# A change to a kernel

A Trainium2 kernel in raw Bass. Each change is traced through the code before it is run; then its result is given, and at the end why.

## The inputs

From the reference program:

~~~python
D_MODEL = 1024
BATCH = 1
SEQ = 512
DEPTH = 2
ATT_HEADS = 8
ATT_KV_HEADS = 2
HEAD_DIM = 64
IDX_HEADS = 8
IDX_DIM = 64
TOPK_MAX = 256
Q_BLOCK = 128
ROPE_THETA = 10000.0
RWKV_HEADS = 4
RWKV_HEAD = 64
RWKV_DECAY_LORA = 32
RWKV_A_LORA = 32
RWKV_MV_LORA = 32
RWKV_GATE_LORA = 64
RWKV_GN_EPS = 64e-5
GDN_HEADS = 4
GDN_HEAD = 64
GDN_CONV = 4
GDN_CHUNK = 64
D_FF = 2816
NORM_EPS = 1e-6
ATT_W = ATT_HEADS * HEAD_DIM
KV_W = ATT_KV_HEADS * HEAD_DIM
RWKV_W = RWKV_HEADS * RWKV_HEAD
GDN_W = GDN_HEADS * GDN_HEAD
MIX_W = ATT_W + RWKV_W + GDN_W
ATT_SPLITS = (ATT_W, KV_W, KV_W, IDX_HEADS * IDX_DIM, IDX_DIM, IDX_HEADS)
RWKV_SPLITS = (RWKV_W, RWKV_W, RWKV_W, RWKV_DECAY_LORA, RWKV_A_LORA, RWKV_GATE_LORA)
GDN_SPLITS = (GDN_W, GDN_W, GDN_W, GDN_W, GDN_HEADS, GDN_HEADS)
RWKV_IN = sum(RWKV_SPLITS)
GROUP_SPLITS = (sum(ATT_SPLITS), RWKV_IN, sum(GDN_SPLITS))
IN_W = sum(GROUP_SPLITS)
GRID_W = 64
CTX_LEN = 256
N_EVEN = (DEPTH + 1) // 2
N_ODD = DEPTH // 2
def setup_inputs(seed=0):
    out = dict(first_inputs(seed))
    for name, value in second_inputs(seed + 1).items():
        if name != "x":
            out[name + "_2"] = value
    return out
def setup_inputs(seed=0):
    import zlib
    import numpy as np
    out = dict(_drawn_inputs(seed))
    spreads = {}
    factors = {'att_q_norm': 8.0,
     'att_k_norm': 8.0,
     'rwkv_a0': 3.08,
     'rwkv_gn_w': 5.625,
     'rwkv_gn_b': 5.206,
     'rwkv_v0': 8.0,
     'rwkv_v_down': 7.233,
     'rwkv_v_up': 7.099,
     'gdn_o_norm': 4.679,
     'ctx_2': 6.401,
     'ada_b_2': 2.751,
     'norm1_g_2': 2.783,
     'norm2_g_2': 4.311,
     'q_norm_g_2': 8.0,
     'kv_norm_g_2': 8.0,
     'q_gain_2': 8.0,
     'k_gain_2': 8.0}
    for name, (base, spread) in spreads.items():
        noise = np.random.default_rng([zlib.crc32(name.encode()), seed]).standard_normal(out[name].shape)
        drawn = base * np.exp(spread * noise) if base else spread * noise
        out[name] = __import__('jax').numpy.asarray(drawn.astype(out[name].dtype))
    for name, factor in factors.items():
        out[name] = (out[name] * factor).astype(out[name].dtype)
    return out
~~~

## The kernel

This version passes the check below. Parts that the changes do not touch are left out, as marked.

~~~python
from contextlib import ExitStack
import numpy as np
import concourse.bass as bass
from concourse import mybir
P = 128
T = 512
D = 1024
KD = D // P
FF = 2816
NF = FF // P
DEPTH = 2
TB = T // P
CTX = 256
TK = T + CTX
HD = 64
QKD = 96
NORM_EPS = 1e-6
RING = 4
FFN_ORDER = (7, 4, 5, 6, 0, 1, 2, 3)
TILE = 1024
# ... lines 21 to 34 left out
BASE = {}
N_TILES = 0
for _name, _n in PHASES:
    BASE[_name] = N_TILES
# ... lines 39 to 45 left out
ADA_PER_FFN = ADA_TILES // 4
# ... lines 47 to 74 left out
EPS_NORM, EPS_L2, EPS_GN, EPS_ONE = range(4)
# ... lines 76 to 82 left out
def build_program(nc, io, out):
    run = [n for n, _ in PHASES]
    stream_tiles = N_SLOTS
    with ExitStack() as ctx:
        def sb(name, shape, dt=F32):
            return ctx.enter_context(nc.sbuf_tensor(name, shape, dt))
        S = {}
# ... lines 90 to 115 left out
        with nc.sbuf_tensor("w_raw", [P, RING, TILE], F32) as w_raw:
            pass
        w_lo = sb("w_lo", [P, RING, TILE], F32R)
        with nc.sbuf_tensor("core_mem", [P, 16, T], F32) as core_mem:
            pass
        h_hi = sb("h_hi", [P, KD, T], F32R)
        h_lo = sb("h_lo", [P, KD, T], F32R)
        with ExitStack() as ffn_scope:
            a_hi = ffn_scope.enter_context(nc.sbuf_tensor("a_hi", [P, NF, T], F32R))
            a_lo = ffn_scope.enter_context(nc.sbuf_tensor("a_lo", [P, NF, T], F32R))
            ada_raw = ffn_scope.enter_context(nc.sbuf_tensor("ada_raw", [P, 2, TILE], F32))
        with ExitStack() as mla_scope:
            def rounded(name, shape):
                return mla_scope.enter_context(nc.sbuf_tensor(name, shape, F32R))
# ... lines 130 to 138 left out
        mem = sb("mem", [P, 48, T])
        ps = ctx.enter_context(nc.psum_tensor("ps", [P, 8, T], F32))
        def const(name, lo=0, n=P):
            return consts[:, CONST_AT[name] + lo:CONST_AT[name] + lo + n]
        def param(name, c=0, n=1):
            return params[:, PARAM_AT[name] + c:PARAM_AT[name] + c + n]
# ... lines 145 to 152 left out
        RW_AT, CONV_AT = 12 * T, 20 * T
        rw = flat[:, RW_AT:RW_AT + 7 * (T + 1)].rearrange("p (c t) -> p c t", t=T + 1)
        cv = flat[:, CONV_AT:CONV_AT + 6 * (T + 3)].rearrange("p (c t) -> p c t", t=T + 3)
        U_KI, U_QI, U_K, U_Q, U_V, U_MISC = 0, 2, 6, 7, 1, 11
        U_Z, U_Y = 27, 29
# ... lines 158 to 166 left out
        U_QG, U_KG, U_BONUS, U_DELTA, U_NORMED = 33, 9, 35, 0, 2
# ... lines 168 to 185 left out
        HALF = T // 2
# ... lines 187 to 206 left out
            p = tile - FIRST_INDEX_TILE
            return p if 0 <= p < len(INDEX_PAIRS) else None
        FROM_LAST = (KD - 1, *range(KD - 1))
        RAW_NEXT = {"ffn0": "att_in0", "mix_out0": "ffn1", "ffn1": "ffn2", "ffn2": "att_in1", "mix_out1": "ffn3", "ffn4": "dft_group"}
        RAW = {after: name for name, after in RAW_NEXT.items()}
# ... lines 212 to 218 stand in the diff
            return FFN_ORDER if RAW[name].startswith("ffn") else tuple(range(KD))
        def raw_gain(name, k):
            if name == "dft_group":
                return gmod[:, 1, k:k + 1]
            n = int(name[-1])
            return param("ffn_g" if name.startswith("ffn") else "mix_g", KD * n + k)
# ... lines 225 to 230 stand in the diff
        SHIFT_PAIR = 2
        def fold_banks(p):
            return ((4, 5), (6, 1), (2, 3))[p % 3]
        def last_pair(p):
            return p == len(FOLD_PAIRS) - 1
        def folds(p):
            return [mem[:, 40 + 2 * (p % 2) + part, :] for part in range(2)]
# ... lines 238 to 303 left out
        def ada_col(layer, part, k, which=0):
            q = (6 * layer + part) * KD + k
            return ada[:, which, q:q + 1]
        def ada_cols(layer, part, which=0):
# ... lines 308 to 310 left out
        w_loaded = [ctx.enter_context(nc.semaphore(f"w_loaded{s}")) for s in range(RING)]
        ada_loaded = [ctx.enter_context(nc.semaphore(f"ada_loaded{s}")) for s in range(2)]
        sem("basics_loaded", "consts_loaded", "w_hi_ready", "w_lo_ready", "w_used", "out_stored")
        sem("sq_ready", "ss_ready", "std_ready", "rtok_ready", "rstd_ready", "hf_ready", "h_hi_ready", "h_ready", "x_ready")
# ... lines 315 to 319 left out
        sem("proj_out", "rot_ready", "roped", "head_sq", "head_sum", "head_std", "head_inv", "head_spread", "head_done")
# ... lines 321 to 328 left out
        sem("mean_ready", "centred")
# ... lines 330 to 335 left out
        def _(sp):
            first, last = 2 * P, CONST_AT["eps"]
            half = KD // 2
            x_t = io["x_t"].rearrange("(k p) t -> p k t", p=P)
            sp.dma_start(x[:, 0:half, :], x_t[:, 0:half, :]).then_inc(x_loaded[0], 16)
            sp.dma_start(consts[:, 0:first], io["consts"][:, 0:first]).then_inc(S["basics_loaded"], 16)
            levels, merge = CONST_AT["levels"], CONST_AT["levels"] + SMALL_LEVEL * P
            sp.dma_start(consts[:, last:levels], io["consts"][:, last:levels]).then_inc(S["basics_loaded"], 16)
            sp.dma_start(params[:, :], io["params"]).then_inc(S["basics_loaded"], 16)
            sp.dma_start(x[:, half:, :], x_t[:, half:, :]).then_inc(x_loaded[1], 16)
            for s in range(RING):
                sp.dma_start(w_raw[:, s, :], io["tiles"][s]).then_inc(w_loaded[s], 16)
            sp.dma_start(consts[:, first:last], io["consts"][:, first:last]).then_inc(S["consts_loaded"], 16)
            sp.dma_start(consts[:, levels:], io["consts"][:, merge:merge + P]).then_inc(S["consts_loaded"], 16)
            sp.dma_start(lora[:, :, :], io["lora"].rearrange("l p n -> p l n")).then_inc(S["consts_loaded"], 16)
            sp.dma_start(v_down[:, :, :], io["v_down"].rearrange("(c p) n -> p c n", p=P)).then_inc(S["consts_loaded"], 16)
            sp.dma_start(v_up[:, :], io["v_up"]).then_inc(S["consts_loaded"], 16)
            base = BASE["mla_in"]
            reordered = [base + p for p in range(len(MLA_ORDER)) if MLA_ORDER[p] != p]
            def load_tile(t, skipped=0):
                sp.wait_ge(S["w_used"], t + 1 - RING)
                tile = base + MLA_ORDER[t - base] if t in reordered else t + skipped
                sp.dma_start(w_raw[:, t % RING, :], io["tiles"][tile]).then_inc(w_loaded[t % RING], 16)
            def load_tiles(start, stop, skipped=0):
                whole = range(-(-start // RING), stop // RING)
                for t in range(start, RING * whole.start):
                    load_tile(t, skipped)
                with sp.Fori(whole.start, whole.stop) as i:
                    for r in range(RING):
                        sp.wait_ge(S["w_used"], RING * i + (r + 1 - RING))
                        sp.dma_start(w_raw[:, r, :], io["tiles"][RING * i + (r + skipped)]).then_inc(w_loaded[r], 16)
                for t in range(RING * whole.stop, stop):
                    load_tile(t, skipped)
            def spread_gates(l):
                sp.wait_ge(S["beta_ready"], l + 1)
                sp.dma_start(gates[0], mem[ROW_B:ROW_B + 4, U_MISC, :]).then_inc(S["gates_moved"], 16)
                sp.wait_ge(S["gates_moved"], 32 * l + 16)
                sp.wait_ge(S["bonus_sum"], l + 1)
                for h in range(4):
                    sp.dma_start(core_mem[HD * (h % 2):HD * (h % 2) + HD, R_SQ + h // 2, :], gates[0, h].partition_broadcast(HD)).then_inc(S["beta_spread"], 16)
                sp.wait_ge(S["g_ready"], l + 1)
                sp.dma_start(gates[1], soft).then_inc(S["gates_moved"], 16)
                sp.wait_ge(S["gates_moved"], 32 * l + 32)
                sp.wait_ge(S["bonus_taken"], l + 1)
                for h in range(4):
                    sp.dma_start(sil[HD * (h % 2):HD * (h % 2) + HD, h // 2, :], gates[1, h].partition_broadcast(HD)).then_inc(S["g_spread"], 16)
# ... lines 382 to 393 stand in the diff
            sines = BASE["dft_time"] + 1
            load_tiles(reordered[-1] + 1, sines)
            load_tile(sines, 1)
            load_tiles(sines + 1, stream_tiles, SKIPPED["dft_time"])
            sp.wait_ge(S["x_ready"], KD * sum(n.startswith("ffn") or n.endswith("_out") or "mix_out" in n for n in run))
            sp.dma_start(out.rearrange("(k p) t -> p k t", p=P), x[:, :, :]).then_inc(S["out_stored"], 16)
            sp.wait_ge(S["vf_moved"], 16)
            sp.wait_ge(S["out_stored"], 16)
        @block.gpsimd
        def _(pool):
            def low_part(s, count):
                pool.wait_ge(S["w_hi_ready"], count)
                nc.gpsimd.tensor_tensor(w_lo[:, s, :], w_raw[:, s, :], w_hi[:, s, :].bitcast(F32),
                                        ALU.subtract).then_inc(S["w_lo_ready"], 1)
# ... lines 408 to 418 left out
            pool.wait_ge(S["w_used"], BASE["dft_group"])
            pool.wait_ge(S["w_lo_ready"], cosines + 2)
# ... lines 421 to 426 left out
        def _(act):
            seen = {}
            def due(name, n=1):
                seen[name] = seen.get(name, 0) + n
                return seen[name]
# ... lines 432 to 434 left out
            def round_tile(t, i=None, step=RING):
                if i is None and t >= stream_tiles:
                    return
                turn = t // RING + 1
                act.wait_ge(w_loaded[t % RING], 16 * turn if i is None else 16 * i + 16 * turn)
                nc.scalar.activation(w_hi[:, t % RING, :], w_raw[:, t % RING, :], ACT.Copy).then_inc(S["w_hi_ready"], 1)
            def square_x(n, k, updates):
                if updates:
                    act.wait_ge(S["x_ready"], KD * (updates - 1) + n + 1)
                else:
                    act.wait_ge(x_loaded[k // (KD // 2)], 16)
                norms = seen.get("norms", 0)
                if n == 0 and norms:
                    act.wait_ge(S["ss_ready"], norms)
                if n > len(squares):
                    act.wait_ge(S["sq_added"], (KD - 2) * norms + n - len(squares))
                nc.scalar.activation(square_slot(n), x[:, k, :], ACT.Square).then_inc(S["sq_ready"], 1)
            def load_sqrt():
                link(nc.scalar.activation(unused[:, :], eps(EPS_ONE), ACT.Sqrt))
            def load_silu():
                link(nc.scalar.activation(unused[:, :], eps(EPS_ONE), ACT.Silu))
            def raise_raw(name, k):
                nc.scalar.activation(raw_parts(name)[0][:, k, :], x[:, k, :], ACT.Copy, scale=raw_gain(name, k)).then_inc(S["raw_hi"], 1)
            def norm_raw(name, updates):
                order, base = raw_order(name), BASE[name]
                early, todo = seen.pop("early"), order[seen.pop("raw_early"):]
# ... lines 461 to 465 left out
                nc.scalar.activation(rtok[:, :], ps[:, 7, 0:TB], ACT.Sqrt, scale=1.0 / D, bias=eps(EPS_NORM)).then_inc(S["std_ready"], 1)
                for t in seen.pop("late_tiles"):
# ... lines 468 to 493 left out
                for t in seen.pop("late_tiles"):
                    round_tile(t)
                round_h(range(KD), shift)
            def round_out(base, updates, after=None):
                load_sqrt()
                for k in range(KD - 1):
                    square_x(k, k, updates + 1)
                    if after:
                        raise_raw(after, k)
                    round_tile(base + k + 4)
                seen["raw_early"] = KD - 1
                seen["early"] = KD - 1
                seen["late_tiles"] = [base + KD - 1 + 4]
            def round_h(chunks, shift=None):
                for n, k in enumerate(chunks):
                    act.wait_ge(S["hf_ready"], due("hf_ready"))
                    if shift is None:
                        ins = nc.scalar.activation(h_hi[:, k, :], sil[:, n % 2, :], ACT.Copy)
                    else:
                        ins = nc.scalar.activation(h_hi[:, k, :], sil[:, n % 2, :], ACT.Identity, bias=shift(k))
                    ins.then_inc(S["h_hi_ready"], 1)
# ... lines 515 to 581 left out
                seen["late_tiles"] = [down + NF - 2 + 4, down + NF - 1 + 4]
            act.wait_ge(S["basics_loaded"], 48)
            seen["late_tiles"] = range(2, RING)
            def head_roots(bank, chunks, scale, which_eps):
                act.wait_ge(S["head_sum"], due("head_sum"))
                n = 2 * TB * chunks
                nc.scalar.activation(head_tok[:, 0:n], ps[:, bank, 0:n], ACT.Sqrt, scale=scale, bias=eps(which_eps)).then_inc(S["head_std"], 1)
            def attention(l, order, updates):
# ... lines 590 to 638 left out
                def meanwhile(i):
# ... lines 640 to 677 left out
                    if i == 31:
                        act.wait_ge(S["conv_ready"], l + 1)
                        nc.scalar.activation(mem[:, U_QG:U_QG + 2, :], core_mem[:, G_CONV:G_CONV + 2, :], ACT.Silu)
                        nc.scalar.activation(mem[:, U_KG:U_KG + 2, :], core_mem[:, G_CONV + 2:G_CONV + 4, :], ACT.Silu).then_inc(S["act_order"], 1)
                        act.wait_ge(S["act_order"], due("act_order"))
                        for at, unit in ((0, U_QG), (2, U_KG)):
                            nc.scalar.activation(mem[:, U_NORMED + at:U_NORMED + at + 2, :], mem[:, unit:unit + 2, :], ACT.Square).then_inc(S["head_sq"], 1)
# ... lines 685 to 689 left out
                for j in range(N_PAIRS + 1):
                    for i in (2 * j - 2, 2 * j - 1) if j else ():
# ... lines 692 to 695 left out
                        nc.scalar.activation(core_mem[:, S_PT + i % 2, 0:w], ps[:, 4 + i % 2, 0:w], ACT.Copy).then_inc(S["pt_out"], 1)
# ... lines 697 to 705 left out
            def factors_out():
                act.wait_ge(S["ot_ready"], due("ot"))
                nc.scalar.activation(core_mem[:, S_OUT, :], ps[:, 4, :], ACT.Copy).then_inc(S["o_factor"], 1)
            def turn_out(dest):
                n = due("turned")
                act.wait_ge(S["turned"], n)
                nc.scalar.activation(dest, ps[:, turn_bank(n), :], ACT.Copy).then_inc(S["turned_out"], 1)
            def recurrences(l, updates):
# ... lines 714 to 727 left out
                post(l, updates)
            def spread_diagonal(l, n):
                act.wait_ge(S["diagonal_ready"], TB * l + n + 1)
                for q in range(4):
                    columns = all_heads(inv_t_units(n))[:, :, 32 * q:32 * q + 32]
                    ins = nc.scalar.activation(columns, C_M32, ACT.Copy, scale=QUARTER[:, q:q + 1])
                ins.then_inc(S["diagonal_spread"], 1)
            def core_step(l, n):
                b = TB * l + n
                def take_products(lev, w):
                    for g in range(2):
                        act.wait_ge(S["t1_ready"], merge_turn(b, lev, g) + 1)
                        nc.scalar.activation(core_mem[:, C_T1 + g, 0:w], ps[:, 2 + g, 0:w], ACT.Copy).then_inc(S["t1_out"], 1)
# ... lines 741 to 746 stand in the diff
                if n < TB:
                    for g in range(2):
                        act.wait_ge(S["dx_ready"], merge_turn(b, 5, g) + 1)
                        inv, inv_t = (heads(u[:, g, :]) for u in (inv_units(n), inv_t_units(n)))
                        half_heads = lambda at: ps[:, 4 + g, at:at + HALF].rearrange("p (h t) -> p h t", h=4)
                        for q in range(2):
                            low, odd, compact_rows = slice(64 * q, 64 * q + 32), slice(64 * q + 32, 64 * q + 64), slice(32 * q, 32 * q + 32)
                            nc.scalar.activation(inv[odd, :, low], half_heads(0)[odd, :, compact_rows], ACT.Copy)
                            ins = nc.scalar.activation(inv_t[low, :, odd], half_heads(HALF)[compact_rows, :, compact_rows], ACT.Copy)
                        ins.then_inc(S["merged32"], 1)
                    take_products(6, HALF)
                if n:
                    act.wait_ge(S["u_ready"], b)
                    nc.scalar.activation(C_U, ps[:, 0, :], ACT.Copy).then_inc(S["u_out"], 1)
                if n < TB:
                    for g in range(2):
                        act.wait_ge(S["dx_ready"], merge_turn(b, 6, g) + 1)
                        inv_t = heads(inv_t_units(n)[:, g, :])
                        nc.scalar.activation(inv_t[0:HD, :, HD:P], ps[0:HD, 4 + g, HALF:T].rearrange("p (h t) -> p h t", h=4), ACT.Copy).then_inc(S["merged64"], 1)
                if n + 1 < TB:
                    spread_diagonal(l, n + 1)
                if n:
                    act.wait_ge(S["y_ready"], b)
                    at = (n - 1) * P
                    by_pair = lambda first: ps[:, first:first + 5:4, 0:P]
                    nc.scalar.activation(rw[:, 0:2, 1 + at:1 + at + P], by_pair(2), ACT.Copy)
                    nc.scalar.activation(mem[:, 37:39, blk(n - 1)], by_pair(3), ACT.Copy).then_inc(S["y_out"], 1)
            def post(l, updates):
                act.wait_ge(S["y_out"], TB * (l + 1))
# ... lines 776 to 788 stand in the diff
                    act.wait_ge(S["x_ready"], KD * updates)
                    act.dma_start(ctx_x, io["ctx_t"].rearrange("(k p) t -> p k t", p=P)).then_inc(S["ctx_loaded"], 16)
                    act.dma_start(consts2, io["consts_2"]).then_inc(S["consts_loaded"], 16)
                norm_x(order, updates, load_ctx, lambda k: ada_col(0, 0, k))
                act.wait_ge(S["ctx_loaded"], 16)
                nc.scalar.activation(ctx_sq, ctx_x, ACT.Square).then_inc(S["ctx_sq"], 1)
                def latent(m):
                    bank, ctx_bank = LATENT_BANKS[m]
                    if m < 3:
                        nc.scalar.activation(cq_hi[:, m, :], ps[:, bank, :], ACT.Copy, scale=param("mla_qn", m))
                        nc.scalar.activation(mem2[:, CQ_STD + m, :], ps[:, bank, :], ACT.Square).then_inc(S["lat_taken"], 1)
                    elif m < 5:
                        for part, source in ((slice(0, T), ps[:, bank, :]), (slice(T, TK), ps[:, ctx_bank, 0:CTX])):
                            nc.scalar.activation(ckv_hi[:, m - 3, part], source, ACT.Copy, scale=param("mla_kvn", m - 3))
                            ins = nc.scalar.activation(ckv_sq[:, m - 3, part], source, ACT.Square)
                        ins.then_inc(S["lat_taken"], 1)
                    else:
                        nc.scalar.activation(kpe[PE_ROWS, 0:T], ps[PE_ROWS, bank, :], ACT.Copy)
                        nc.scalar.activation(kpe[PE_ROWS, T:TK], ps[PE_ROWS, ctx_bank, 0:CTX], ACT.Copy).then_inc(S["lat_taken"], 1)
                for p, m in enumerate(MLA_ORDER):
                    act.wait_ge(S["w_used"], base + p + 1)
                    if m < 6:
                        latent(m)
                    elif m % 3 == 0:
# ... lines 813 to 815 left out
                        nc.scalar.activation(mem2[:, j % 2, :], ps[:, 0, :], ACT.Copy).then_inc(S["c_out"], 1)
                    if p == 2:
                        act.wait_ge(S["ctx_sum"], 1)
                        nc.scalar.activation(mem2[:, CTX_STD, 0:CTX], ps[:, 6, 0:CTX], ACT.Sqrt, scale=1.0 / D, bias=eps(EPS_NORM)).then_inc(S["ctx_std"], 1)
                    if p == 3:
                        act.wait_ge(S["ctx_f"], 1)
                        nc.scalar.activation(hc_hi[:, :, :], ctx_x, ACT.Copy).then_inc(S["ctx_hi"], 1)
# ... lines 823 to 830 left out
                def norm_unit(u):
                    if u in UNITS_LAST:
                        act.wait_ge(S["w_used"], base + UNITS_LAST[u])
# ... lines 834 to 842 left out
                def turned_out(u):
                    for x, turn in enumerate(turns(u)):
# ... lines 845 to 850 left out
                        nc.scalar.activation(out, heads(ps[0:QKD, 4 + turn % 4, :]), ACT.Copy, scale=gain).then_inc(S["qk_out"], 1)
                act.wait_ge(S["lat_inv"], 1)
                act.wait_ge(S["tables_ready"], 1)
                for u in range(QK_UNITS + V_UNITS):
                    if u < QK_UNITS:
                        norm_unit(u)
                    else:
                        n = u - QK_UNITS
                        if u in UNITS_LAST:
                            act.wait_ge(S["w_used"], base + UNITS_LAST[u])
                        else:
                            act.wait_ge(S["vtok_ready"], units_before(u, QK_UNITS))
                        nc.scalar.activation(vtok[:, n, :], ps[:, latent_bank(u), :], ACT.Copy, scale=lat_factor[:, TB + n:TB + n + 1]).then_inc(S["vtok_out"], 1)
# ... lines 864 to 884 left out
            def mla_outputs_out():
                t = due("ot") - 1
                act.wait_ge(S["ot_ready"], t + 1)
                nc.scalar.activation(mem2[:, Y_MLA:Y_MLA + 4, blk(t % TB)], heads(ps[:, 7, :]), ACT.Copy).then_inc(S["y_att_out"], 1)
            def fourier(order, updates):
                t = BASE["dft_group"]
                seen.pop("raw_early")
                for n in range(seen.pop("early"), KD):
                    square_x(n, order[n], updates)
                for k in order[KD // 2:]:
                    raise_raw("dft_group", k)
                act.wait_ge(S["ss_ready"], due("norms"))
                nc.scalar.activation(rtok[:, :], ps[:, 7, 0:TB], ACT.Sqrt, scale=1.0 / D, bias=eps(EPS_NORM)).then_inc(S["std_ready"], 1)
                late = list(seen.pop("late_tiles"))
                act.wait_ge(S["rtok_ready"], seen["norms"])
                for p, (g, n) in enumerate(FOLD_PAIRS):
# ... lines 901 to 907 stand in the diff
                        nc.scalar.activation(g_hi[:, 4 * g + 2 * part + n, :], source, ACT.Copy).then_inc(S["g_hi_ready"], 1)
                    if p in (1, 3):
                        round_tile(late.pop(0))
                    if p == SHIFT_PAIR:
                        nc.scalar.activation(shift_sum, ps[0:KD // 2, 0, 0:2 * P], ACT.Copy, scale=float(T / np.sqrt(T * 256)))
                round_tile(t + 4)
                for u in range(5, 7):
                    round_tile(t + u)
                round_h(TIME_CHUNKS)
                round_out(BASE["fourier_out"], updates)
            updates, order = 0, range(KD)
            for name in run:
                l = int(name[-1]) if name[-1].isdigit() else None
                if name.startswith("ffn"):
                    ffn(l, order, updates, (lambda k: ada_col(l - 4, 3, k)) if l >= 4 else None)
                    updates, order = updates + 1, FFN_ORDER
# ... lines 924 to 927 left out
                if name.startswith("mix_out"):
                    recurrences(l, updates)
                    updates, order = updates + 1, range(KD)
                if name == "mla_out":
                    mla(order, updates)
                    updates, order = updates + 1, range(KD)
                if name == "fourier_out":
                    fourier(order, updates)
                    updates, order = updates + 1, range(KD)
        @block.vector
        def _(dve):
            seen = {}
            def due(name, n=1):
                seen[name] = seen.get(name, 0) + n
                return seen[name]
# ... lines 943 to 945 left out
            def split_h(chunks, make, shift=None):
                todo, before = None, seen.get("h_hi_ready", 0)
                for n, k in enumerate(list(chunks) + [None]):
                    if k is not None:
                        if n >= 2:
                            dve.wait_ge(S["h_ready"], before + n - 1)
                        make(k, sil[:, n % 2, :]).then_inc(S["hf_ready"], 1)
                    if todo is not None:
                        dve.wait_ge(S["h_hi_ready"], due("h_hi_ready"))
                        slot, hi = sil[:, (n - 1) % 2, :], h_hi[:, todo, :].bitcast(F32)
                        if shift is None:
                            ins = nc.vector.tensor_tensor(h_lo[:, todo, :], slot, hi, ALU.subtract)
                        else:
                            ins = nc.vector.scalar_tensor_tensor(h_lo[:, todo, :], slot, shift(todo), hi, ALU.add, ALU.subtract)
                        ins.then_inc(S["h_ready"], 1)
                    todo = k
# ... lines 962 to 970 left out
            def lower_raw(name, k):
                hi, lo = raw_parts(name)
                dve.wait_ge(S["raw_hi"], due("raw_hi"))
                nc.vector.scalar_tensor_tensor(lo[:, k, :], x[:, k, :], raw_gain(name, k), hi[:, k, :].bitcast(F32), ALU.mult, ALU.subtract).then_inc(S["raw_lo"], 1)
# ... lines 975 to 999 left out
            def ffn(n, gain, shift, gate):
# ... lines 1001 to 1030 left out
                if n < 4:
                    for j in range(ADA_PER_FFN - NF):
                        ada_tile(n, j, NF // 2, 1)
                    lo = ADA_PER_FFN * n
# ... lines 1035 to 1047 left out
                        nc.vector.scalar_tensor_tensor(x[:, k, :], ps[:, k, :], gate(k), x[:, k, :], ALU.mult, ALU.add).then_inc(S["x_ready"], 1)
# ... lines 1049 to 1075 left out
                nc.vector.tensor_copy(wide, head_tok[:, 0:n].unsqueeze(2).to_broadcast([P, n, HD])).then_inc(S["head_inv"], 1)
# ... lines 1077 to 1126 left out
                        nc.vector.scalar_tensor_tensor(mem[:, U_K + s, :], mem[:, U_K + s, :], gain, ps[:, 4 + s % 2, :], ALU.mult, ALU.mult).then_inc(S["head_done"], 1)
# ... lines 1128 to 1175 left out
                        V.tensor_tensor(kk, kk, ps[:, 0:2, :], ALU.mult).then_inc(S["head_done"], 1)
# ... lines 1177 to 1299 left out
                V.tensor_tensor(k, k, ps[:, 4:6, :], ALU.mult).then_inc(S["head_done"], 1)
# ... lines 1301 to 1307 left out
                V.scalar_tensor_tensor(q, q, HD ** -0.5, ps[:, 2:4, :], ALU.mult, ALU.mult).then_inc(S["head_done"], 1)
# ... lines 1309 to 1351 left out
            def spread_inverses(l, n):
# ... lines 1353 to 1357 left out
                spread = lambda units: units.rearrange("p u (h q c) -> p (u h) q c", h=4, q=4)
                quarter = QUARTER.unsqueeze(1).unsqueeze(3).to_broadcast([P, 8, 4, 32])
                V.tensor_tensor(spread(inv_units(n)), C_X32.unsqueeze(2).to_broadcast([P, 8, 4, 32]), quarter, ALU.mult).then_inc(S["small_ready"], 1)
            def core_step(l, n):
# ... lines 1362 to 1364 left out
                half = slice(0, HALF), slice(HALF, T)
                def merge16(g):
# ... lines 1367 to 1369 left out
                    V.tensor_tensor(odds(inv_t, 4), odds(inv_t, 4), compact(ps[:, 4 + g, half[1]], 4), ALU.add).then_inc(S["merged16"], 1)
# ... lines 1371 to 1383 left out
                def next_state():
# ... lines 1385 to 1391 left out
                    link(V.tensor_tensor(state[:, 0:2, :], state[:, 0:2, :], pairs(ps[:, 1, half[0]]), ALU.add))
# ... lines 1393 to 1398 left out
                    take_grams(l, n + 1)
                    small_blocks(l, n + 1)
                if n == 0:
                    dve.wait_ge(S["turned"], 10 * (l + 1))
                    V.tensor_tensor(mem[:, 37:39, :], mem[:, U_QG:U_QG + 2, :], mem[:, 41:43, :], ALU.mult)
# ... lines 1404 to 1409 stand in the diff
                        merge16(g)
                if n + 1 < TB:
                    lower_corners(n + 1)
                    substitute(range(15, 0, -1))
                    spread_inverses(l, n + 1)
                if 0 < n < TB:
                    next_state()
# ... lines 1417 to 1430 stand in the diff
                dve.wait_ge(S["head_done"], due("head_done", 2))
                for c in range(2):
                    ins = V.tensor_scalar(y[:, c, :], y[:, c, :], param(f"gn_w{l}", c), param(f"gn_b{l}", c), ALU.mult, ALU.add)
                link(ins)
                link(V.tensor_tensor(y, y, mem[:, U_BONUS:U_BONUS + 2, :], ALU.add))
                def make(k, slot):
                    if k < 6:
                        return V.tensor_tensor(slot, y[:, k - 4, :], mem[:, 43 + k - 4, :], ALU.mult)
                    return V.tensor_tensor(slot, o[:, k - 6, :], mem[:, U_Z + k - 6, :], ALU.mult)
# ... lines 1440 to 1447 stand in the diff
                seen["raw_early"] = KD - 1
            def modulate(layer, part, gain, which=0, slot=0):
                link(nc.vector.scalar_tensor_tensor(gmod[:, slot, :], ada_cols(layer, part + 1, which), 1.0, gain, ALU.add, ALU.mult))
            def add_gated(base, layer):
                for k in range(KD):
                    dve.wait_ge(S["w_used"], base + k + 1)
                    nc.vector.scalar_tensor_tensor(x[:, k, :], ps[:, (k - 1) % KD, :], ada_col(layer, 2, k), x[:, k, :], ALU.mult, ALU.add).then_inc(S["x_ready"], 1)
                    if k < KD - 1:
                        add_square(k)
            def mla():
                V = nc.vector
                modulate(0, 0, param("mix_g", 2 * KD, KD))
                modulate(0, 0, param("mix_g", 2 * KD, KD), 1, 1)
# ... lines 1461 to 1487 left out
                V.tensor_tensor(hc_lo[:, :, :], ctx_x, hc_hi[:, :, :].bitcast(F32), ALU.subtract).then_inc(S["ctx_ready"], 1)
# ... lines 1489 to 1491 left out
                def conv(j):
# ... lines 1493 to 1495 left out
                    dve.wait_ge(S["w_used"], at + 2)
# ... lines 1497 to 1501 left out
                    dve.wait_ge(S["w_used"], at + 3)
# ... lines 1503 to 1537 left out
                for u in range(QK_UNITS):
# ... lines 1539 to 1547 left out
                    spread = lambda w: inv.unsqueeze(2).to_broadcast([P, h, w])
                    if u < Q_UNITS:
                        V.scalar_tensor_tensor(tok, source, factor, spread(QKD), ALU.mult, ALU.mult).then_inc(S["qk_scaled"], 1)
                        dve.wait_ge(S["qk_scaled"], u + 1)
                        rope_tokens(tok[:, :, HD:QKD], over(cos_gain[:, n, :], h), over(sin_gain[:, n, :], h), by_head(rope_temp, 4), h).then_inc(S["qk_done"], 1)
                    else:
                        V.scalar_tensor_tensor(tok[:, :, 0:HD], source, factor, spread(HD), ALU.mult, ALU.mult).then_inc(S["qk_scaled"], 1)
                        V.tensor_tensor(tok[:, :, HD:QKD], over(kpe_roped[:, n - TB, :], h), spread(32), ALU.mult).then_inc(S["qk_done"], 1)
# ... lines 1556 to 1587 left out
            def fourier():
# ... lines 1589 to 1597 left out
                for p, (g, n) in enumerate(FOLD_PAIRS):
# ... lines 1599 to 1601 left out
                        dve.wait_ge(S["g_split"], 2 * p - 2)
                    V.scalar_tensor_tensor(folds(p)[0], far, rtok[:, n + 2:n + 3], FOLD_PART, ALU.mult, ALU.add).then_inc(S["folded"], 1)
                    V.scalar_tensor_tensor(folds(p)[1], far, negative[:, n + 2:n + 3], FOLD_PART, ALU.mult, ALU.add).then_inc(S["folded"], 1)
                    for part, source in enumerate(folds(p)):
                        u = 4 * g + 2 * part + n
                        dve.wait_ge(S["g_hi_ready"], 2 * p + part + 1)
# ... lines 1608 to 1614 stand in the diff
            for name in run:
                l = int(name[-1]) if name[-1].isdigit() else None
                if name.startswith("ffn") and l < 4:
                    ffn(l, lambda k: param("ffn_g", KD * l + k), None, lambda k: 0.5)
                if name == "ffn0":
                    dve.wait_ge(S["consts_loaded"], 80)
                if name.startswith("rec_in"):
                    attention(l)
                if name.startswith("mix_out"):
# ... lines 1624 to 1626 left out
                if name.startswith("ffn") and l >= 4:
                    modulate(l - 4, 3, param("ffn_g", KD * l, KD))
# ... lines 1629 to 1632 left out
        def _(pe):
            seen = {}
            def due(name, n=1):
                seen[name] = seen.get(name, 0) + n
                return seen[name]
            def products(bank, slot, cols, hi, lo, first, last, w_first=True):
                wh, wl = w_hi[:, slot, cols:cols + P], w_lo[:, slot, cols:cols + P]
                nc.tensor.matmul(bank, wh, hi, start=first, stop=False, skip_group_check=True)
                nc.tensor.matmul(bank, wh, lo, start=False, stop=False, skip_group_check=True)
                return nc.tensor.matmul(bank, wl, hi, start=False, stop=last, skip_group_check=True)
            def linear_tile(bank, t, i=None, step=RING, between=None):
                pe.wait_ge(S["w_lo_ready"], t + 1 if i is None else step * i + (t + 1))
# ... lines 1645 to 1648 left out
                ins.then_inc(S["w_used"], 1)
            def first_tiles(t, banks=(0, 1), order=range(KD)):
                pe.wait_ge(S["w_lo_ready"], t + 2)
                for n, k in enumerate(order):
                    pe.wait_ge(S["h_hi_ready"], due("h_ready"))
                    for r in range(2):
                        block, slot = slice(k * P, (k + 1) * P), (t + r) % RING
                        nc.tensor.matmul(ps[:, banks[r], :], w_hi[:, slot, block], h_hi[:, k, :], start=(n == 0), stop=False, skip_group_check=True)
                        nc.tensor.matmul(ps[:, banks[r], :], w_lo[:, slot, block], h_hi[:, k, :], start=False, stop=False, skip_group_check=True)
                    pe.wait_ge(S["h_ready"], seen["h_ready"])
                    for r in range(2):
                        block, slot = slice(k * P, (k + 1) * P), (t + r) % RING
                        ins = nc.tensor.matmul(ps[:, banks[r], :], w_hi[:, slot, block], h_lo[:, k, :], start=False, stop=(n == KD - 1), skip_group_check=True)
                        if n == KD - 1:
                            ins.then_inc(S["w_used"], 1)
# ... lines 1664 to 1754 left out
            def head_sums(chunks, bank, column=0):
                for c, chunk in enumerate(chunks):
                    for n in range(TB):
                        at = 2 * TB * (column + c) + 2 * n
                        ins = nc.tensor.matmul(ps[:, bank, at:at + 2], chunk[:, blk(n)], const("ones_head")[:, 0:P:HD], start=True, stop=True)
                return ins
            def head_spread(chunk, bank):
                for n in range(TB):
                    ins = nc.tensor.matmul(ps[:, bank, blk(n)], chunk[:, blk(n)], const("ident"), start=True, stop=True)
                return ins
            def head_norms(chunks, sums, banks):
                pe.wait_ge(S["head_sq"], due("head_sq"))
                head_sums(chunks, sums).then_inc(S["head_sum"], 1)
                pe.wait_ge(S["head_inv"], due("head_inv"))
                for chunk, bank in zip(chunks, banks):
                    ins = head_spread(chunk, bank)
                ins.then_inc(S["head_spread"], 1)
            def mem_units(*units):
                return [mem[:, u, :] for u in units]
            def attention(l):
# ... lines 1775 to 1782 left out
                def head_sum(s):
# ... lines 1784 to 1891 left out
                            ins = nc.tensor.matmul(ps[:, c, :], const("ones_head"), squares_of_keys[c], start=True, stop=True)
# ... lines 1893 to 1985 left out
            def core_step(l, n):
# ... lines 1987 to 1996 left out
                slot = lambda ru, hh, j: ru[:, P * j + HD * hh:P * j + HD * hh + HD]
# ... lines 1998 to 2054 left out
                def outputs():
                    pe.wait_ge(S["u_out"], b)
# ... lines 2057 to 2095 left out
                            lower_products(lev, g)
                    if n:
                        stage()
                    if n < TB:
                        for g in range(2):
                            inverse_products(lev, g)
# ... lines 2102 to 2116 stand in the diff
                    linear_tile(ps[:, k - 1, :], base + k, between=sum_first if k == KD - 1 else None)
                seen["sum_begun"] = 1
            def linear_ctx(bank, t):
                for k in range(KD):
                    products(bank, t % RING, k * P, hc_hi[:, k, :], hc_lo[:, k, :], k == 0, k == KD - 1)
            def mla():
                base = BASE["mla_in"]
                norm_sums()
                first_tiles(base)
                for p, m in enumerate(MLA_ORDER):
# ... lines 2127 to 2129 left out
                    if p == 3:
                        pe.wait_ge(S["ctx_added"], 1)
                        nc.tensor.matmul(ps[:, 6, 0:CTX], const("ones"), ctx_sq[:, 0, :], start=True, stop=True).then_inc(S["ctx_sum"], 1)
                    if m < 6:
                        bank, ctx_bank = LATENT_BANKS[m]
                        if m >= 3:
                            pe.wait_ge(S["ctx_ready"], 1)
                            pe.wait_ge(S["w_lo_ready"], t + 1)
# ... lines 2138 to 2141 left out
                    else:
                        j, part = (m - 6) // 3, (m - 6) % 3
                        if j == 0 and part < 2:
                            pe.wait_ge(S["lat_lo"], part + 1)
                        if j:
                            pe.wait_ge(S[("c_out", "u_taken", "conv_taken")[part]], j)
# ... lines 2148 to 2168 left out
                def products_of(u):
# ... lines 2170 to 2175 left out
                    if u < Q_UNITS:
                        half, n = divmod(u, TB)
                        pe.wait_ge(S["w_lo_ready"], base + 2 * half + 2)
                        out = bank[:, 0:4 * QKD].rearrange("p (s h d) -> p s h d", s=2, h=2)
                        weights = lambda w, k: w[:, 2 * half:2 * half + 2, 0:6 * P].rearrange("p s (h k m) -> p s h k m", h=2, k=3)[:, :, :, k, 0:QKD]
                        chunks, hi, lo = 3, cq_hi, cq_lo
                    elif u < QK_UNITS:
                        n = u - Q_UNITS
                        pe.wait_ge(S["w_lo_ready"], base + 6)
                        out = bank.rearrange("p (s h d) -> p s h d", s=2, h=4)
                        weights = lambda w, k: w[:, 0:2, :].rearrange("p s (h k m) -> p s h k m", h=4, k=2)[:, :, :, k, 0:HD]
                        chunks, hi, lo = 2, ckv_hi, ckv_lo
                    else:
# ... lines 2189 to 2192 left out
                        chunks, hi, lo = 2, ckv_hi, ckv_lo
# ... lines 2194 to 2340 left out
    both = np.stack([g, u], 1).reshape(2 * NF, P, TILE)
# ... lines 2342 to 2369 left out
        for part in (1, 2, 0):
# ... lines 2371 to 2418 left out
def _consts():
# ... lines 2420 to 2422 left out
    half = HD // 2
# ... lines 2424 to 2448 left out
def kernel(**inputs):
# ... lines 2450 to 2456 left out
        "tiles": _tile_stream(a),
# ... lines 2458 to 2467 left out
    io = {n: nc.dram_tensor("in_" + n, v.shape, mybir.dt.from_np(v.dtype), kind="ExternalInput").ap() for n, v in arrays.items()}
# ... lines 2469 to 2472 left out
~~~

## The check

Each version is built for the chip and then run in the instruction-level simulator with its race detector on. The run must end, and the outputs must be finite and agree with the reference within bounds. A version can fail by a data race, a semaphore race, a deadlock, NaN or inf, wrong values, a read of memory that it has not written, or a refusal by the build. The simulator fills memory that was never written with NaN and refuses most reads of bytes that still belong to an earlier tile.

## Change 1, to the kernel above

~~~diff
--- before.py
+++ after.py
@@ -212,7 +212,7 @@
         def raw_parts(name):
             if RAW[name].startswith("ffn"):
                 return h_hi, h_lo
-            return a_lo[:, 6:6 + KD, :], a_lo[:, 6 + KD:6 + 2 * KD, :]
+            return a_hi[:, 0:KD, :], a_hi[:, KD:2 * KD, :]
         def raw_banks(name):
             return 4, 5
         def raw_order(name):
@@ -225,6 +225,11 @@
         def raw_rstd(name):
             return mem[:, 27 if name.startswith("ffn") else 47, :]
         ATT_ORDER = (0, 3, 2, 1)
+        MIX_BANKS = (0, 1, 7, 5, 6, 4, 2, 3)
+        attended_hi = a_lo[:, 17:21, :]
+        attended_lo = a_lo[:, U_Y - NF:U_Y - NF + 4, :]
+        def mix_place(base, k, part):
+            return base + KD // 2 * part + k // 2
         FOLD_PAIRS = [(g, n) for g in (2, 3, 0, 1) for n in range(2)]
         TIME_CHUNKS = (4, 5, 6, 7, 0, 1, 2, 3)
         TIME_BANKS = (7, 0, 2, 3, 4, 5, 6, 1)
@@ -382,12 +387,21 @@
                 sp.wait_ge(S["conv_ready"], l + 1)
                 for h in range(4):
                     sp.dma_start(mem[:, 20:24, blk(2 * (h % 2) + h // 2)], gates[1, h].rearrange("(n t) -> n t", t=P).partition_broadcast(P)).then_inc(S["dt_spread"], 16)
+            def load_half_tiles(t, tile, part):
+                sp.wait_ge(S["w_used"], t + 1 - RING)
+                half = D // 2
+                sp.dma_start(w_raw[:, t % RING, :].rearrange("p (k c) -> p k c", k=2),
+                             io["tiles"][tile:tile + 2, :, half * part:half * part + half].rearrange("k p c -> p k c")).then_inc(w_loaded[t % RING], 16)
             start = RING
             for l in range(DEPTH):
-                stop = BASE[f"mix_out{l}"] + RING
-                load_tiles(start, stop)
-                spread_gates(l)
-                start = stop
+                mix = BASE[f"mix_out{l}"]
+                load_tiles(start, mix)
+                for part in range(2):
+                    for k in range(0, KD, 2):
+                        load_half_tiles(mix_place(mix, k, part), mix + k, part)
+                    if part == 0:
+                        spread_gates(l)
+                start = mix + KD
             load_tiles(start, reordered[0])
             for t in reordered:
                 load_tile(t)
@@ -741,6 +755,9 @@
                 if n < TB:
                     take_products(4, T)
                     take_products(5, HALF)
+                if n == TB:
+                    for k in range(4):
+                        nc.scalar.activation(attended_hi[:, k, :], mem[:, U_Y + k, :], ACT.Copy).then_inc(S["h_hi_ready"], 1)
                 if n:
                     act.wait_ge(S["r_ready"], b)
                     nc.scalar.activation(C_R, ps[:, 6, :], ACT.Copy).then_inc(S["r_out"], 1)
@@ -776,13 +793,23 @@
                 nc.scalar.activation(mem[:, U_KG:U_KG + 2, :], mem[:, 37:39, :], ACT.Square).then_inc(S["head_sq"], 1)
                 act.wait_ge(S["centred"], l + 1)
                 nc.scalar.activation(mem[:, 33:35, :], rw[:, 0:2, 1:T + 1], ACT.Square).then_inc(S["head_sq"], 1)
-                round_h((0, 1))
+                base = BASE[f"mix_out{l}"]
                 head_roots(4, 2, 1.0 / HD, EPS_NORM)
-                round_h((2, 3))
-                act.wait_ge(S["head_spread"], due("head_spread"))
-                head_roots(2, 2, 1.0 / HD, EPS_GN)
+                round_tile(base + 4)
+                head_roots(4, 2, 1.0 / HD, EPS_GN)
+                round_tile(base + 5)
                 round_h(range(4, KD))
-                round_out(BASE[f"mix_out{l}"], updates, RAW_NEXT[f"mix_out{l}"])
+                for t in range(base + 6, base + KD):
+                    round_tile(t)
+                load_sqrt()
+                for k in range(KD - 1):
+                    square_x(k, k, updates + 1)
+                    raise_raw(RAW_NEXT[f"mix_out{l}"], k)
+                    if k % 2:
+                        round_tile(base + KD + k // 2)
+                seen["raw_early"] = KD - 1
+                seen["early"] = KD - 1
+                seen["late_tiles"] = [base + KD + 3]
             def mla(order, updates):
                 base = BASE["mla_in"]
                 def load_ctx():
@@ -901,7 +928,7 @@
                     if last_pair(p):
                         act.wait_ge(S["w_used"], t + 1)
                     else:
-                        act.wait_ge(S["bank_done"], p + 1)
+                        act.wait_ge(S["bank_done"], DEPTH * KD // 2 + p + 1)
                     nc.scalar.activation(FOLD_PART, ps[:, fold_banks(p)[0], :], ACT.Copy, scale=rtok[:, n:n + 1]).then_inc(S["raw_scaled"], 1)
                     for part, source in enumerate(folds(p)):
                         act.wait_ge(S["folded"], 2 * p + part + 1)
@@ -1404,6 +1431,10 @@
                     V.scalar_tensor_tensor(mem[:, 24:26, :], mem[:, 39:41, :], -1.0, mem[:, 41:43, :], ALU.mult, ALU.mult).then_inc(S["gdn_ready"], 1)
                 if n:
                     a_grams()
+                if n == TB:
+                    for k in range(4):
+                        dve.wait_ge(S["h_hi_ready"], due("h_hi_ready"))
+                        V.tensor_tensor(attended_lo[:, k, :], mem[:, U_Y + k, :], attended_hi[:, k, :].bitcast(F32), ALU.subtract).then_inc(S["h_ready"], 1)
                 if n < TB:
                     dve.wait_ge(S["small_ready"], b + 1)
                     for g in range(2):
@@ -1417,14 +1448,11 @@
             def post(l):
                 V = nc.vector
                 y, o = rw[:, 0:2, 1:T + 1], mem[:, 37:39, :]
-                attended = lambda k, slot: V.tensor_copy(slot, mem[:, U_Y + k, :])
                 dve.wait_ge(S["mean_ready"], l + 1)
-                V.scalar_tensor_tensor(y, ps[:, 0:2, :], -1.0 / HD, y, ALU.mult, ALU.add).then_inc(S["centred"], 1)
-                split_h((0, 1), attended)
+                V.scalar_tensor_tensor(y, ps[:, 2:4, :], -1.0 / HD, y, ALU.mult, ALU.add).then_inc(S["centred"], 1)
                 head_inverse(mem[:, U_KG:U_KG + 2, :], 2)
-                split_h((2, 3), attended)
                 dve.wait_ge(S["head_spread"], due("head_spread"))
-                V.scalar_tensor_tensor(o, o, param(f"o_norm{l}"), ps[:, 4:6, :], ALU.mult, ALU.mult).then_inc(S["head_done"], 1)
+                V.scalar_tensor_tensor(o, o, param(f"o_norm{l}"), ps[:, 2:4, :], ALU.mult, ALU.mult).then_inc(S["head_done"], 1)
                 head_inverse(mem[:, 33:35, :], 2)
                 dve.wait_ge(S["head_spread"], due("head_spread"))
                 V.tensor_tensor(y, y, ps[:, 2:4, :], ALU.mult).then_inc(S["head_done"], 1)
@@ -1440,8 +1468,11 @@
                 split_h(range(4, KD), make)
                 base = BASE[f"mix_out{l}"]
                 for k in range(KD):
-                    dve.wait_ge(S["w_used"], base + k + 1)
-                    V.tensor_tensor(x[:, k, :], x[:, k, :], ps[:, (k - 1) % KD, :], ALU.add).then_inc(S["x_ready"], 1)
+                    if k % 2:
+                        dve.wait_ge(S["w_used"], mix_place(base, k, 1) + 1)
+                    else:
+                        dve.wait_ge(S["bank_done"], KD // 2 * l + k // 2 + 1)
+                    V.tensor_tensor(x[:, k, :], x[:, k, :], ps[:, MIX_BANKS[k], :], ALU.add).then_inc(S["x_ready"], 1)
                     if k < KD - 1:
                         add_square(k)
                         lower_raw(RAW_NEXT[f"mix_out{l}"], k)
@@ -1608,7 +1639,7 @@
                         V.tensor_tensor(g_lo[:, u, :], source, g_hi[:, u, :].bitcast(F32), ALU.subtract).then_inc(S["g_split"], 1)
                 def in_time(c, slot):
                     j = TIME_CHUNKS.index(c)
-                    dve.wait_ge(S["bank_done"], len(FOLD_PAIRS) + j)
+                    dve.wait_ge(S["bank_done"], DEPTH * KD // 2 + len(FOLD_PAIRS) + j)
                     return V.tensor_copy(slot.rearrange("p (u two) -> p two u", two=2), ps[:, TIME_BANKS[j], :].rearrange("p (two u) -> p two u", two=2))
                 split_h(TIME_CHUNKS, in_time)
                 add_gated(BASE["fourier_out"], 1)
@@ -2102,15 +2133,51 @@
                 if n:
                     outputs()
             def post(l):
+                base = BASE[f"mix_out{l}"]
+                def half_tile(k, part):
+                    t = mix_place(base, k, part)
+                    pe.wait_ge(S["w_lo_ready"], t + 1)
+                    for j in range(4):
+                        if part == 0 and k == 0:
+                            pe.wait_ge(S["h_ready"], due("h_ready"))
+                        if part == 1 and k == 0:
+                            pe.wait_ge(S["h_ready"], due("h_ready"))
+                        hi, lo = (attended_hi[:, j, :], attended_lo[:, j, :]) if part == 0 else (h_hi[:, 4 + j, :], h_lo[:, 4 + j, :])
+                        ins = products(ps[:, MIX_BANKS[k], :], t % RING, D // 2 * (k % 2) + P * j, hi, lo, part + j == 0, part == 1 and j == 3)
+                    if k % 2:
+                        ins.then_inc(S["w_used"], 1)
+                    elif part:
+                        ins.then_inc(S["bank_done"], 1)
+                def spread(units):
+                    pe.wait_ge(S["head_inv"], due("head_inv"))
+                    for u, bank in zip(units, (2, 3)):
+                        ins = head_spread(mem[:, u, :], bank)
+                    ins.then_inc(S["head_spread"], 1)
+                def sums(units):
+                    pe.wait_ge(S["head_sq"], due("head_sq"))
+                    head_sums(mem_units(*units), 4).then_inc(S["head_sum"], 1)
+                pe.wait_ge(S["u_out"], TB * (l + 1))
+                half_tile(0, 0)
                 pe.wait_ge(S["y_out"], TB * (l + 1))
                 for c in range(2):
-                    ins = nc.tensor.matmul(ps[:, c, :], const("ones_head"), rw[:, c, 1:T + 1], start=True, stop=True)
+                    ins = nc.tensor.matmul(ps[:, 2 + c, :], const("ones_head"), rw[:, c, 1:T + 1], start=True, stop=True)
                 ins.then_inc(S["mean_ready"], 1)
-                head_norms(mem_units(U_KG, U_KG + 1), 4, (4, 5))
-                head_norms(mem_units(33, 34), 2, (2, 3))
-                due("head_done", 2)
-                base = BASE[f"mix_out{l}"]
-                out_tiles(base)
+                squares_o, squares_y = (U_KG, U_KG + 1), (33, 34)
+                sums(squares_o)
+                half_tile(1, 0)
+                pe.wait_ge(S["centred"], l + 1)
+                spread(squares_o)
+                sums(squares_y)
+                half_tile(2, 0)
+                pe.wait_ge(S["head_done"], due("head_done"))
+                spread(squares_y)
+                for k in range(3, 6):
+                    half_tile(k, 0)
+                pe.wait_ge(S["head_done"], due("head_done"))
+                for k in range(6, KD):
+                    half_tile(k, 0)
+                for k in range(KD):
+                    half_tile(k, 1)
             def out_tiles(base, order=range(KD)):
                 first_tiles(base, (7, 0), order)
                 for k in range(2, KD):
~~~

### Trace

1. Hunks in order.
- `raw_parts`: a_lo 6..21 becomes a_hi 0..15.
- New names `MIX_BANKS`, `attended_hi`, `attended_lo`, `mix_place`.
- SP: half-tile loads into w_raw; gates are spread between the two parts.
- ACT `core_step`: four copies at n == TB, h_hi_ready +4.
- ACT `post`: new order of head roots and tile roundings.
- ACT `fourier`: bank_done offset by 8.
- DVE `core_step`: four subtracts, h_ready +4.
- DVE `post`: mean and spreads read banks 2,3; additions use MIX_BANKS.
- DVE `in_time`: bank_done offset by 8.
- PE `post`: `half_tile`, sums in bank 4, spreads in banks 2,3, no `out_tiles`.

2. Where do the new names lie? a_hi and a_lo (22 units each) and ada_raw (2 x 1024 columns, 4 units) leave their scope before `mem = sb("mem", [P, 48, T])`: 22+22+4 = 48. So mem unit u is a_hi u, or a_lo u-22. `attended_lo` is a_lo 7..10, mem 29..32, which is U_Y in place. `attended_hi` is a_lo 17..20, mem 39..42. Neither touches core_mem, which lies under h_hi and h_lo while the core runs.

3. Is the in-place subtract ordered? ACT copies U_Y+k and increments h_hi_ready; DVE waits `due("h_hi_ready")`, then subtracts over U_Y+k. Each k has its own count. The copy is written F32R and read back bitcast, as in `split_h`. PE waits h_ready four times before reading.

4. Counts per layer: h_hi_ready is 4 + 4 = 8, as before. DVE takes 4 dues in `core_step` and 4 in `split_h`. hf_ready is now 4, and `round_h(range(4, KD))` takes 4. h_ready is 8; PE takes 4 dues at part 0, k=0 and 4 at part 1, k=0. `before` in `split_h` includes the first four, so its third trip waits before+1, which is right.

5. Tiles. Part 0 loads places base..base+3 (k=0,2,4,6), part 1 base+4..base+7. A DMA puts columns 0:512 (or 512:1024) of tiles k and k+1 side by side. PE reads column `512*(k%2)+128*j`, so k=3, j=2 gives 768, block 2 of tile 3. Part 0 pairs blocks 0..3 with the attended units, part 1 blocks 4..7 with h units 4..7. The start flag is `part + j == 0`, once per bank; stop comes at part 1, j=3. Values agree.

6. Slot reuse: w_used rises at odd k only, after both halves of a slot are read. For base+4, SP waits w_used >= base+1, met by `half_tile(1, 0)`. Eight increments come per layer, so the absolute counts later hold. ACT rounds base+4 to base+7, then base+8,9,10 at k=1,3,5 and base+11 late: the same total as before. At k=1, base+8 needs w_used base+5, which PE gives at k=1 of part 1, with nothing from ACT needed in between.

7. Does the head chain hang? PE: u_out, tile 0, y_out, mean, sums o, tile 1, centred, spread o (head_inv). ACT's first `head_roots` precedes `round_tile(base + 4)`, so head_inv comes through DVE. The round waits for tile 1, which PE has already issued. SP must finish `spread_gates`, whose printed waits are for earlier stages. Then sums y feeds the second roots. DVE raises head_done for o after spread o; PE then spreads y. Its second head_done frees tiles 6 and 7. No cycle appears in printed lines.

8. The ACT wait on head_spread is removed; head_tok is protected without it. The second roots wait head_sum, raised after PE waited head_inv, thus after DVE read head_tok. The same chain covers bank 4 between the two sums.

9. PSUM banks. Bank 0 is written after u_out = TB*(l+1), when ACT has read U. Outputs sit in banks 2,3,6,7, which no `half_tile` touches before y_out. Mean uses 2,3; DVE reads them and increments centred; PE waits centred before spread o. Spread y waits head_done. Tile 5 takes bank 4 after head_inv of y; tiles 6 and 7 take 2,3 after the second head_done. Banks 5 and 6 are taken later than y_out. In printed code no two engines share a bank unordered, as the PSUM page of the Trainium skill demands.

10. Even k additions wait bank_done 4l + k/2 + 1, odd ones w_used at place+1; matmuls complete in order. Layer 1, k=6 waits 8, the eighth increment. Fourier waits add DEPTH*KD//2 = 8. A hidden bank_done wait cannot be checked.

11. Next phase: raw products go to banks 4 and 5. Formerly they were read by the additions at k=5 and k=6; now at k=5 and k=3, so a hidden guard that sufficed still does. Bank 7 holds k=2 instead of k=0, and the early `sum_first` is gone along with `sum_begun`. The first norm of the run also has nothing begun, but the body of `norm_sums` is left out. It should start only when squares are added, which on DVE follows k=2.

12. Raw parts in mem 0..15: ACT writes unit 0 after x_ready, thus after part 1 of k=0 and after DVE's `make` read y in units 12..14. A pending DMA on vf from these units, or squares placed there, would matter; those lines are left out. The ffn itself writes a_hi 0 only after the first pair, whose products read the raw parts.

13. Riskiest: ACT writes mem 39..42 at n == TB with no wait of its own. Printed readers, `mem[:, 39:41, :]` and `mem[:, 41:43, :]` at n == 0, are old by then: ACT waited y_ready for later chunks. Does `next_state` at n=3 read decays in 41..42? Its multiplier lines are left out, and nothing printed orders it before ACT's copies. That stays open, not a finding.

14. Weighing: all printed counts, banks and layouts close. The riskiest new access is the copy into mem 39..42, closed only against its printed readers by `act.wait_ge(S["y_ready"], b)` of the earlier steps. If it fails, a data race there or in mem 0..15 is the likeliest. The forecast is a pass.

Verdict before the run: it passes the check (chance of passing: 68 in 100).

### Result

The version passed the check.

## Why change 1 passed

A near version failed with a data race:

~~~text
PsumBankConflict: PSUM bank conflict (core 0): Activation READ(ps) and the earlier PE WRITE(ps) both use PSUM bank 7, partitions 0-31, and nothing orders them: the earlier instruction is PE instruction #3164 and engine Activation is only synchronized with PE instructions through #3152.
Prior Instruction I-10524 :  PE Matmult out=[dt.float32@ps_set+3584:[[4096, 128], [1, 512]]] in=[dt.float32r@a_lo_set+10240:[[11264, 128], [1, 512]], dt.float32r@w_lo_set+1408:[[4096, 128], [1, 128]]] start_tensor_calc=False stop_tensor_calc=False tile_size=(128, 128) tile_position=(0, 0) 
[cut]
~~~

From that version to this one:

~~~diff
--- before.py
+++ after.py
@@ -226,5 +226,5 @@
             return mem[:, 27 if name.startswith("ffn") else 47, :]
         ATT_ORDER = (0, 3, 2, 1)
-        MIX_BANKS = (7, 5, 0, 1, 6, 4, 2, 3)
+        MIX_BANKS = (0, 1, 7, 5, 6, 4, 2, 3)
         attended_hi = a_lo[:, 17:21, :]
         attended_lo = a_lo[:, U_Y - NF:U_Y - NF + 4, :]
~~~

The riskiest place is `half_tile(0, 0)`, which PE issues before `pe.wait_ge(S["y_out"], TB * (l + 1))`. At that point ACT may still have to read the last outputs: `by_pair(2)` covers banks 2 and 6, `by_pair(3)` banks 3 and 7. The guard right before it is `pe.wait_ge(S["u_out"], TB * (l + 1))`, which shows that ACT has copied bank 0 into `C_U`. `MIX_BANKS[0] = 0` puts the early tile in exactly that bank.

The near version had `MIX_BANKS[0] = 7`. Its message names a PE write at ps+3584, which is 7 × 512, with a_lo+10240, unit 20, or `attended_hi` 3: the last product, j = 3, of the early tile. The later ACT read of bank 7 is likely `by_pair(3)`; its wait on `y_ready` covers only PE work before that tile. Besides the conflict, the tile could overwrite the outputs before ACT reads them.

In this version bank 7 belongs to k = 2, issued after the `y_out` wait. Bank 0 has no reader there until DVE's addition, which waits on `bank_done`.

The rule, from the message and the PSUM page, is that two engines may not touch one bank and quadrant unordered.

The trace in hindsight. The forecast was right. Step 9 decided it: bank 0 is written after `u_out`, and the outputs sit in banks 2, 3, 6 and 7, untouched before `y_out`. It passes over bank 1, taken by k = 1 after `y_out`. Step 14 ranks the copy into mem 39..42 as riskiest, while the near version shows the early tile's bank was the tighter place. Steps 10 to 13 rested partly on left-out lines: other `bank_done` waits, `norm_sums`, the users of mem 0..15 and the inputs of `next_state`. The pass settles those doubts for the simulator's run; on the chip they are not run.

To carry over. When a matmul is moved ahead of an evacuation wait, list the banks that the earlier semaphore frees and those that the later one still covers, then check that the bank table's entry for the moved tile is in the first list.
